# A change to a kernel

A Trainium2 kernel in raw Bass. Each change is traced through the code before it is run; then its result is given, and at the end why.

## The inputs

From the reference program:

~~~python
D_MODEL = 1024
BATCH = 1
SEQ = 512
DEPTH = 1
DA_HEADS = 8
DA_HEAD_DIM = 64
DA_V_DIM = 2 * DA_HEAD_DIM
DA_QK = DA_HEADS * 2 * DA_HEAD_DIM
DA_WIDTH = DA_HEADS * DA_V_DIM
DN_HEADS = 8
DN_KEY_DIM = 128
DN_VAL_DIM = 128
DN_QK = DN_HEADS * DN_KEY_DIM
DN_WIDTH = DN_HEADS * DN_VAL_DIM
DN_CONV = 4
DN_CHUNK = 64
MEM_LEN = 256
CA_HEADS = 4
CA_HEAD_DIM = 256
CA_WIDTH = CA_HEADS * CA_HEAD_DIM
N_BRANCH = 3
BRANCH_WIDTH = 1024
D_FF = 4 * D_MODEL
REL_BUCKETS = 32
REL_MAX_EXACT = 16
REL_MAX_DIST = 128
Q_BLOCK = 128
EPS = 1e-6
IN_SPLITS = (DA_QK, DA_QK, DA_WIDTH,
             DN_QK, DN_QK, DN_WIDTH, DN_WIDTH,
             DN_HEADS, DN_HEADS,
             CA_WIDTH,
             N_BRANCH * D_MODEL)
IN_WIDTH = sum(IN_SPLITS)
SPLIT_IDX = tuple(int(i) for i in np.cumsum(IN_SPLITS)[:-1])
kernel_name = "hybrid_diffattn_gdn_memxattn_gated_merge"
_drawn_inputs = setup_inputs
def setup_inputs(seed: int = 0) -> dict:
    key = jax.random.key(seed)
    ks = jax.random.split(key, 24)
    nrm = jax.random.normal
    f32 = jnp.float32
    return {
        "x": nrm(ks[0], (BATCH, SEQ, D_MODEL), f32),
        "mem": nrm(ks[1], (BATCH, MEM_LEN, D_MODEL), f32),
        "rel_bias": 0.5 * nrm(ks[2], (REL_BUCKETS, DA_HEADS), f32),
        "w_in": nrm(ks[3], (DEPTH, D_MODEL, IN_WIDTH), f32) * D_MODEL ** -0.5,
        "conv_w": nrm(ks[4], (DEPTH, DN_CONV, 2 * DN_QK + DN_WIDTH), f32) * DN_CONV ** -0.5,
        "dn_a_log": jnp.log(jax.random.uniform(ks[5], (DEPTH, DN_HEADS), f32, 1.0, 16.0)),
        "dn_dt_bias": 0.1 * nrm(ks[6], (DEPTH, DN_HEADS), f32),
        "dn_norm_g": 1.0 + 0.1 * nrm(ks[7], (DEPTH, DN_VAL_DIM), f32),
        "da_lambda": 0.1 * nrm(ks[8], (DEPTH, 4, DA_HEAD_DIM), f32),
        "da_subln_g": 1.0 + 0.1 * nrm(ks[9], (DEPTH, DA_V_DIM), f32),
        "mem_norm_g": 1.0 + 0.1 * nrm(ks[10], (DEPTH, D_MODEL), f32),
        "w_mem_kv": nrm(ks[11], (DEPTH, D_MODEL, 2 * CA_WIDTH), f32) * D_MODEL ** -0.5,
        "w_branch": nrm(ks[12], (DEPTH, N_BRANCH, BRANCH_WIDTH, D_MODEL), f32) * BRANCH_WIDTH ** -0.5,
        "w_out": nrm(ks[13], (DEPTH, D_MODEL, D_MODEL), f32) * D_MODEL ** -0.5,
        "ln_mix_pre": 1.0 + 0.1 * nrm(ks[14], (DEPTH, D_MODEL), f32),
        "ln_mix_post": 1.0 + 0.1 * nrm(ks[15], (DEPTH, D_MODEL), f32),
        "ln_ff_pre": 1.0 + 0.1 * nrm(ks[16], (DEPTH, D_MODEL), f32),
        "ln_ff_post": 1.0 + 0.1 * nrm(ks[17], (DEPTH, D_MODEL), f32),
        "w_ff1": nrm(ks[18], (DEPTH, D_MODEL, D_FF), f32) * D_MODEL ** -0.5,
        "w_ff2": nrm(ks[19], (DEPTH, D_FF, D_MODEL), f32) * D_FF ** -0.5,
    }
def setup_inputs(seed=0):
    import zlib
    import numpy as np
    out = dict(_drawn_inputs(seed))
    spreads = {}
    factors = {'dn_dt_bias': 36.675,
     'mem_norm_g': 4.746,
     'dn_a_log': 3.177,
     'dn_norm_g': 4.55,
     'da_subln_g': 2.768}
    for name, (base, spread) in spreads.items():
        noise = np.random.default_rng([zlib.crc32(name.encode()), seed]).standard_normal(out[name].shape)
        drawn = base * np.exp(spread * noise) if base else spread * noise
        out[name] = __import__('jax').numpy.asarray(drawn.astype(out[name].dtype))
    for name, factor in factors.items():
        out[name] = (out[name] * factor).astype(out[name].dtype)
    return out
~~~

## The kernel

This version passes the check below. Parts that the changes do not touch are left out, as marked.

~~~python
import math
from contextlib import ExitStack
import numpy as np
import concourse.bass as bass
from concourse import mybir
F32 = mybir.dt.float32
F32R = mybir.dt.float32r
I32 = mybir.dt.int32
ALU = mybir.AluOpType
ACT = mybir.ActivationFunctionType
AX_X = mybir.AxisListType.X
P = 128
D = 1024
S = 512
KT = D // P
ST = S // P
# ... lines 17 to 19 left out
HA, DA = 8, 64
HB = 8
HC = 4
EPS = 1e-6
LAM_INIT = 0.8 - 0.6 * math.exp(-0.3 * 0)
BUCKETS, MAX_EXACT, MAX_DIST = 32, 16, 128
SPAN = 3 * P
# ... lines 27 to 39 left out
PC_LAM = PC_DTB + HB
PC_POST = PC_LAM + 4 * DA
NPAR = PC_POST + 2 * KT
# ... lines 43 to 96 left out
    tiles = []
# ... lines 98 to 161 left out
    last = {t: ("PE", "main", t) + parts[t][-1] for t in range(n_mix)}
# ... lines 163 to 215 left out
        after = scalar_before(s)
# ... lines 217 to 225 left out
        mm = ("PE", "delta", i)
# ... lines 227 to 318 left out
    tiles, need_free = mixing_tiles()
# ... lines 320 to 323 left out
    tiles = list(tiles)
# ... lines 325 to 341 left out
def view(ap, dims, offset=0):
    return bass.AP(tensor=ap.tensor, offset=ap.offset + offset, ap=[list(ap.ap[0])] + [list(d) for d in dims])
# ... lines 344 to 347 left out
def flat(ap3):
    return ap3.rearrange("p a b -> p (a b)")
def build(nc, weights, x, mem, w_ba, params, consts, onehot, relb, post_g, y_dram, gate_dram, f_dram, frep_dram, out):
    TILES, N_MIX, ORDER_OF, NEED_FREE = plan_tiles()
    NT = len(TILES)
    ATTN, DELTA = attn_steps(), delta_steps()
# ... lines 354 to 356 left out
    dA, dD, dP = counts(DELTA, "A"), counts(DELTA, "D"), counts(DELTA, "P")
# ... lines 358 to 367 left out
    with ExitStack() as ctx:
        def sem(name):
            return ctx.enter_context(nc.semaphore(name))
        def sb_in(c):
            return lambda name, shape, dt=F32: c.enter_context(nc.sbuf_tensor(name, shape, dt))
        sb = sb_in(ctx)
        acc = ctx.enter_context(nc.psum_tensor("acc", [P, 2, 512], F32))
        ps_a = ctx.enter_context(nc.psum_tensor("ps_a", [P, 3, 512], F32))
        ps_d = ctx.enter_context(nc.psum_tensor("ps_d", [P, 3, 512], F32))
        side = [ps_a, ps_d]
        sml = sb("sml", [P, 160])
# ... lines 379 to 383 left out
        ones = sb("ones", [P, P])
        par = sb("par", [P, NPAR])
        smd = sb("smd", [P, 96])
        ident = cst[:, C_ID, :]
# ... lines 388 to 408 left out
        first = ExitStack()
# ... lines 410 to 420 left out
        U, SCR, K, KB, V, TF, XB, LT, TT = (B[n] for n in names)
# ... lines 422 to 426 left out
        WT, O = SCR, LT
# ... lines 428 to 482 left out
        sl = sb_in(late)
        mx_hi = sl("mx_hi", [P, KT, S], F32R)
        mx_lo = sl("mx_lo", [P, KT, S], F32R)
# ... lines 486 to 493 left out
        sl = sb_in(late)
        h_lo = sl("h_lo", [P, 2 * KT, S], F32R)
        h1 = sl("h1", [P, ST, D])
        post = sl("post", [P, D])
        f_T = sl("f_T", [P, KT, S])
        part = ExitStack()
        rows = sb_in(part)("rows", [P, 2, D])
# ... lines 501 to 512 stand in the diff
        wx_lo = sl("wx_lo", [P, WIDE - SPL, KT, P], F32R)
        late.close()
        ld = [sem(f"ld{i}") for i in range(RAW)]
        hi_ready = sem("hi_ready")
        lo_ready = sem("lo_ready")
        tile_used = sem("tile_used")
# ... lines 519 to 559 left out
        d_dve = sem("d_dve")
# ... lines 561 to 577 left out
        gated = sem("gated")
        merged = sem("merged")
# ... lines 580 to 590 stand in the diff
        gp_mm = sem("gp_mm")
        gp_sb = sem("gp_sb")
        gp_out = sem("gp_out")
        hg_ok = sem("hg_ok")
        ss2 = sem("ss2")
        rs2 = sem("rs2")
        n2n = sem("n2n")
# ... lines 598 to 604 stand in the diff
        hl_ok = sem("hl_ok")
        f_ev = sem("f_ev")
        o_done = sem("o_done")
        block = ctx.enter_context(nc.Block())
        g_parts = par[:, PC_LAM:PC_LAM + 2 * HB * ST].rearrange("p (a b) -> p a b", a=2)
        LAMS, LAME, NLAM = smd[:, 2:4], smd[:, 4:6], smd[:, 6:7]
        relb_sb = sml[0:BUCKETS, 32:32 + HA]
        both = sml[0:4 * HB, 40:40 + 2 * HB]
# ... lines 613 to 617 left out
        N_BR = 3 * KT
# ... lines 619 to 637 left out
        LATE = []
# ... lines 639 to 642 left out
        L_F1 = [32, 64]
        L_F2 = [48, 80]
# ... lines 645 to 650 left out
        def hi_of_tile(t):
            return w_hi[:, slot[t]] if slot[t] < SPL else wx_hi[:, slot[t] - SPL]
        def lo_of_tile(t):
            return w_lo[:, slot[t]] if slot[t] < SPL else wx_lo[:, slot[t] - SPL]
# ... lines 655 to 659 left out
        def tiles_of(n):
            return LATE[n][1] if n < len(LATE) else NT
        EXP_KINDS = ("cs", "as0", "as1")
        def small_out(bank, rows=slice(0, P)):
            return ps_d[rows, bank, 0:256].rearrange("p (a b) -> p a b", b=QB)
        def mid_out(bank, rows):
            return ps_d[rows, bank].rearrange("p (a b) -> p a b", b=P // 2)
        def conv_out(kind, h):
            return conv_v[:, h % 2] if kind == "dv" else conv_qk[:, h // 2 % 2, ("dq", "dk").index(kind), h % 2]
        def by_block(kind, p):
            return flat(conv_qk[:, p % 2, ("dq", "dk").index(kind)]).rearrange("p (m s) -> p m s", s=P)
        def row_parts(j):
# ... lines 672 to 685 stand in the diff
            return 2 * half + q // KT, q % KT
        def f2_done(engine, g, i):
            if i < ST - 1:
                engine.wait_ge(f2_mm, (ST - 1) * g + i + 1)
            else:
# ... lines 691 to 707 stand in the diff
            return ap.rearrange("p (a b) -> p a b", b=P)
        @block.sync
        def _(sp):
# ... lines 711 to 714 left out
            sp.dma_start(par[:], params).then_inc(in_par, 16)
            def load(t):
                if t < NT:
                    if t >= RAW:
                        sp.wait_ge(lo_ready, t - RAW + 1)
                    r = t - N_MIX
# ... lines 721 to 726 stand in the diff
                        src = weights[t]
                    sp.dma_start(w_raw[:, t % RAW], src).then_inc(ld[t % RAW], 16)
# ... lines 729 to 737 left out
            def bias(step):
                if step == 0:
                    sp.wait_ge(f_sb, 1)
                    sp.dma_start(f_dram, f_row).then_inc(f_out, 16)
                elif step == 1:
                    sp.wait_ge(f_out, 16)
                    sp.dma_start(frep_dram, bass.AP(tensor=f_dram.tensor, offset=f_dram.offset,
                                                    ap=[[SPAN, HA], [0, P], [1, SPAN]])).then_inc(f_rep, 16)
                elif step == 2:
# ... lines 747 to 752 stand in the diff
                else:
                    sp.wait_ge(g_out, 16 * KT)
                    sp.wait_ge(a_mm, len(ATTN))
                sp.dma_start(g_in[:, r % 2], gate_dram[LATE[r][0][1]]).then_inc(gin[r % 2], 16)
            def store_gate(t):
                sp.wait_ge(gs_ready, n_gate[t] + 1)
                sp.dma_start(gate_dram[TILES[t][1]], gate_st[:]).then_inc(g_out, 16)
            def store_attn(i):
                kind, h = ATTN[i]
                sp.wait_ge(a_act, aA[i + 1])
                if kind == "cv":
                    sp.dma_start(y_dram[2, :, 2 * h:2 * h + 2], y_st[:]).then_inc(y_out, 16)
# ... lines 765 to 781 left out
            for r, (tile, t0, k) in enumerate(LATE):
                if r < N_BR:
                    load(t0 + RAW + 1)
                if r == 0:
                    sp.wait_ge(yb_out, 16 * (HB // 2))
                    sp.wait_ge(g_out, 16 * len(gate_tiles))
                    sp.wait_ge(tile_used, N_MIX)
                    sp.wait_ge(acc_free, N_MIX)
                if r < N_BR:
                    b, m = r // KT, r % KT
                    if r < 2 * KT:
                        sp.wait_ge(yl_ready, KT + max(r - 1, 0))
# ... lines 794 to 799 stand in the diff
                    for t in range(t0 + RAW + 1, t0 + RAW + WIDE):
                        load(t)
                    sp.dma_start(h1[:], x.rearrange("(t p) d -> p t d", p=P)).then_inc(in_h1, 16)
# ... lines 803 to 817 stand in the diff
                    sp.dma_start(out[i * P:(i + 1) * P, c * 512:(c + 1) * 512],
                                 h1[:, i, c * 512:(c + 1) * 512]).then_inc(o_done, 16)
            sp.wait_ge(o_done, 32 * ST)
        @block.gpsimd
        def _(pool):
            nc.gpsimd.memset(ones[:], 1.0).then_inc(ones_set, 1)
# ... lines 824 to 858 left out
            def y_lo_tile(b, kk):
                pool.wait_ge(yh_ready, b * KT + kk + 1)
                src = y_raw[:, kk % 2] if b else y_st[:, kk % 2]
                nc.gpsimd.tensor_tensor(y_lo[b][:, kk], src, y_hi[b][:, kk].bitcast(F32),
# ... lines 863 to 865 left out
                nc.gpsimd.tensor_scalar(gate_st[:], gate_st[:], 0.5, 0.5, ALU.mult, ALU.add).then_inc(gs_ready, 1)
# ... lines 867 to 892 stand in the diff
                    nc.gpsimd.tensor_tensor(h_lo[:, f % 16], sq[:, f % 2], h_hi[:, f % 16].bitcast(F32),
                                            ALU.subtract).then_inc(hl_ok, 1)
        @block.scalar
        def _(act):
            def split_hi(t):
                if t < NT:
                    act.wait_ge(ld[t % RAW], 16 * (t // RAW + 1))
                    if ahead[t] is not None:
                        act.wait_ge(tile_used, ahead[t] + 1)
                    nc.scalar.copy(hi_of_tile(t), w_raw[:, t % RAW]).then_inc(hi_ready, 1)
            def square(j):
# ... lines 904 to 909 left out
                nc.scalar.activation(p_a_scr, x_tok[:, j] if j < ST else m_tok[:, j - ST], ACT.Square,
                                     accum_out=sml[:, j:j + 1]).then_inc(su_sq, 1)
# ... lines 912 to 940 left out
            def evacuate(t):
                kind, j = TILES[t]
                bank = acc[:, t % 2]
# ... lines 944 to 988 left out
            def attn(i):
# ... lines 990 to 1010 left out
                elif kind in ("as0", "as1"):
                    act.wait_ge(a_max, n_max[i + 1])
                    for n, (m, q, col) in enumerate(score_parts[kind], score_cols[kind].start):
                        w = (q + 1) * P
                        last = nc.scalar.activation(p_a[:, m, pack_of[q]:pack_of[q] + w],
                                                    flat(ps_a[:])[:, col:col + w], ACT.Exp,
                                                    bias=nbs[:, n:n + 1], scale=SC_A,
                                                    accum_out=sma[:, 4 * m + q:4 * m + q + 1])
# ... lines 1019 to 1024 left out
            def delta(i):
# ... lines 1026 to 1055 left out
                else:
                    dst = {"dU": U, "dW": WT}[kind]
                    last = nc.scalar.copy(flat(dst[:]), two(ps_d))
                last.then_inc(d_act, 1)
            def decay():
                act.wait_ge(g_mm, 1)
                for m, dst in enumerate((e_in, e_tail, e_all)):
                    last = nc.scalar.activation(flat(dst[:]), ps_d[:, 2, m * 32:(m + 1) * 32], ACT.Exp)
                last.then_inc(g_exp, 1)
            def ba_copy():
                act.wait_ge(ba_rows, 1)
                nc.scalar.copy(ba_T[0:4 * HB], ps_a[0:4 * HB, 2]).then_inc(ba_sb, 1)
            act_work = {"evac": evacuate, "hi": split_hi, "fin": finish, "delta": delta, "attn": attn, "decay": decay,
                        "ba": ba_copy, "beta": beta_and_decay, "bias": bias_values,
# ... lines 1070 to 1091 stand in the diff
                    act.wait_ge(ss2, i)
                nc.scalar.activation(junk[:], h1[:, i], ACT.Square, accum_out=sml[:, 100 + i:101 + i]).then_inc(ss2, 1)
            def scale_row(i):
                act.wait_ge(hg_ok, i + 1)
                act.wait_ge(rs2, i // 2 + 1)
                nc.scalar.mul(rows[:, i % 2], rows[:, i % 2], sml[:, 108 + i:109 + i]).then_inc(n2n, 1)
            def row_hi2(i):
                act.wait_ge(tr2, i + 1)
# ... lines 1100 to 1136 stand in the diff
                    if g < 2:
                        f2_done(act, g, i)
                        nc.scalar.copy(f_tok[:, i, cols], F2_BANKS[g % 2 if g < 2 else 1 - g % 2][i]).then_inc(f_ev, 1)
                    else:
                        n = ST * (g - 2) + i
                        act.wait_ge(f_ev, ST * g + i + 1)
                        if n >= 2:
                            act.wait_ge(f2_sq, n - 1)
# ... lines 1145 to 1160 stand in the diff
                    take_f2(f2_place(r)[0])
        @block.vector
        def _(dve):
            n_own = [0]
            def link(ins):
                n_own[0] += 1
                ins.then_inc(vch, 1)
                dve.wait_ge(vch, n_own[0])
# ... lines 1169 to 1180 left out
            def split_lo(t):
                if t < NT:
                    dve.wait_ge(hi_ready, t + 1)
                    V_.tensor_tensor(lo_of_tile(t), w_raw[:, t % RAW], hi_of_tile(t).bitcast(F32),
                                     ALU.subtract).then_inc(lo_ready, 1)
            def rms_of_two(j, last_to=None):
                v, r, tm = sml[:, j:j + 2], sml[:, 8 + j:10 + j], sml[:, 16 + j:18 + j]
# ... lines 1188 to 1357 left out
            def delta(i):
# ... lines 1359 to 1425 left out
                last.then_inc(d_dve, 1)
# ... lines 1427 to 1431 left out
            dve_work = {"lo": split_lo, "conv": conv, "fin": finish, "delta": delta, "max": attn, "scale": attn_scale,
# ... lines 1433 to 1436 left out
            def y_hi_tile(n):
                dve.wait_ge(y_in[n % 2], 16 * (n // 2 + 1))
# ... lines 1439 to 1459 stand in the diff
                link(V_.tensor_scalar(v, v, 1.0 / D, EPS, ALU.mult, ALU.add))
                rsqrt(r, v, tm, last_to=rs2)
            def row_lo2(i):
                dve.wait_ge(n2h, i + 1)
                c = slice(i * P, (i + 1) * P)
                V_.tensor_tensor(n2_lo[:, :, c], blocks(two(back(i))), n2_hi[:, :, c].bitcast(F32),
                                 ALU.subtract).then_inc(n2l, 1)
            def add_f2(g, i):
                f2_done(dve, g, i)
                part = f_tok[:, i, g % 2 * 512:g % 2 * 512 + 512]
                return V_.tensor_tensor(part, part, F2_BANKS[1 - g % 2][i], ALU.add).then_inc(f_ev, 1)
            def last_rows(i):
                add_f2(3, i)
                v, r, tm = sml[:, 96 + i:97 + i], sml[:, 116 + i:117 + i], sml[:, 120 + i:121 + i]
# ... lines 1474 to 1479 left out
                for c, part in enumerate((f_tok[:, i, 0:512], relu[:, i % 2])):
                    to = h1[:, i, c * 512:(c + 1) * 512]
                    V_.scalar_tensor_tensor(out=to, in0=part, scalar=r, in1=to,
                                            op0=ALU.mult, op1=ALU.add).then_inc(h1_ok, 1)
            for r, (tile, t0, k) in enumerate(LATE):
                if 1 <= r <= 2 * KT:
                    y_hi_tile(r - 1)
                bank = result_bank(r)
                if r < N_BR:
                    b, m = r // KT, r % KT
                    dve.wait_ge(tile_used, tiles_of(r + 1))
                    dve.wait_ge(gin[r % 2], 16 * (r // 2 + 1))
                    if b == 0:
                        V_.tensor_tensor(mix_acc[:, m], bank, g_in[:, r % 2], ALU.mult).then_inc(gated, 1)
                    else:
                        V_.tensor_tensor(g_tmp[:], bank, g_in[:, r % 2], ALU.mult).then_inc(gated, 1)
                        dve.wait_ge(gated, r + 1)
                        ins = V_.tensor_tensor(mix_acc[:, m], mix_acc[:, m], g_tmp[:], ALU.add)
                        link(ins)
                        if b == 2:
# ... lines 1500 to 1532 stand in the diff
                    f = tile[1]
                    dve.wait_ge(tile_used, tiles_of(r + 1))
                    if f >= 2:
                        dve.wait_ge(sq_ok, f - 1)
                    V_.tensor_scalar(relu[:, f % 2], bank, 0.0, None, ALU.max).then_inc(relu_ok, 1)
# ... lines 1538 to 1541 left out
                elif tile[0] == "f2":
                    for t in split_after(r):
                        split_lo(t)
                    g, kp = f2_place(r)
# ... lines 1546 to 1558 left out
        def _(pe):
            mm = nc.tensor.matmul
            def transpose_rows(j):
# ... lines 1562 to 1567 left out
                src = x_tok[:, j] if j < ST else m_tok[:, j - ST]
# ... lines 1569 to 1572 left out
            def beta_and_decay_rows():
                pe.wait_ge(ba_split, 1)
                dst = ps_a[0:4 * HB, 2]
# ... lines 1576 to 1602 left out
            def weight_tile(bank, t, ks, hi_of, lo_of, start, stop, k_wait=None):
                for k in ks:
                    if k_wait is not None:
                        k_wait(k)
                    wh, wl = hi_of_tile(t)[:, k], lo_of_tile(t)[:, k]
                    mm(bank, wh, hi_of(k), start=start and k == 0, stop=False)
                    mm(bank, wh, lo_of(k), start=False, stop=False)
                    last = mm(bank, wl, hi_of(k), start=False, stop=stop and k == KT - 1)
                return last
# ... lines 1612 to 1796 left out
            def decay():
# ... lines 1798 to 1800 left out
                for m, w in enumerate((cst[:, C_UPTO, :], cst[:, C_AFTER, :], ones[:])):
                    last = mm(ps_d[:, 2, m * 32:(m + 1) * 32], w, flat(gdec[:]), start=True, stop=True)
                last.then_inc(g_mm, 1)
            pe_work = {"main": main_part, "delta": delta, "attn": attn, "rows": transpose_rows, "decay": decay,
# ... lines 1805 to 1837 stand in the diff
                bank = result_bank(L_F1[0] + j)[:, cols]
                pe.wait_ge(lo_ready, t + 1)
                if j == 0:
                    pe.wait_ge(n2h, 2 * c + 2)
                    high_high(bank, t, lambda k: n2_hi[:, k, cols])
                    low_high(bank, t, lambda k: n2_hi[:, k, cols])
                    pe.wait_ge(n2l, 2 * c + 2)
                    last = high_low(bank, t, lambda k: n2_lo[:, k, cols])
                else:
                    last = weight_tile(bank, t, range(KT), lambda k: n2_hi[:, k, cols],
                                       lambda k: n2_lo[:, k, cols], True, True)
                if c == 1:
# ... lines 1850 to 1891 stand in the diff
                t, kb = LATE[L_F2[g // 2] + KT * (g % 2) + kp][1], 2 * kp + j
                high, low = h_hi[:, kb, i * P:(i + 1) * P], h_lo[:, kb, i * P:(i + 1) * P]
                wh, wl = (view(flat(w), [[2 * P, 4], [1, P]], j * P) for w in (hi_of_tile(t), lo_of_tile(t)))
                to = blocks(banks[i])
                mm(to, high, wh, start=kb == 0, stop=False)
                mm(to, low, wh, start=False, stop=False)
                return mm(to, high, wl, start=False, stop=kb == 2 * KT - 1)
            def f2_tile(r):
                g, kp = f2_place(r)
# ... lines 1901 to 1911 stand in the diff
                    for j in range(2):
                        if g % 2 == 0:
                            pe.wait_ge(hl_ok, 16 * (g // 2) + 2 * kp + j + 1)
                        for i in range(ST):
                            last = f2_part(g, kp, j, i, banks)
                    last.then_inc(tile_used, 1)
                else:
                    if g % 2 == 0:
                        pe.wait_ge(hl_ok, 16 * (g // 2) + 16)
                    for i in range(ST):
                        for j in range(2):
                            last = f2_part(g, kp, j, i, banks)
                        last.then_inc(f2_mm if i < ST - 1 else tile_used, 1)
            def f2_last_tiles(r):
                g, kp = f2_place(r)
                banks = F2_BANKS[1 - g % 2]
                for i in range(ST):
                    for n in range(F2_LAST):
                        if i == 0:
                            pe.wait_ge(lo_ready, LATE[r + n][1] + 1)
# ... lines 1932 to 1935 left out
                    else:
                        last.then_inc(tile_used, F2_LAST)
            for r, (tile, t0, k) in enumerate(LATE):
                bank = acc[:, r % 2] if r < L_F1[1] else ps_a[:, r % 2]
                if tile[0] == "f2":
                    if r == NT - N_MIX - F2_LAST:
                        f2_last_tiles(r)
# ... lines 1943 to 1959 stand in the diff
                    pe.wait_ge(f_ev, ST)
                if tile[0] == "br":
                    b = r // KT
# ... lines 1963 to 1972 stand in the diff
                weight_tile(bank, t0, range(KT), hi_of, lo_of, True, True, k_wait).then_inc(tile_used, 1)
# ... lines 1974 to 1995 left out
def kernel(**inputs):
# ... lines 1997 to 2016 left out
    tiles = plan_tiles()[0]
    weights = np.empty((len(tiles), P, KT, P), np.float32)
    for n, (kind, j) in enumerate(tiles):
        weights[n] = block_of(kind, j).reshape(KT, P, P).transpose(1, 0, 2)
# ... lines 2021 to 2041 left out
    y_dram = nc.dram_tensor("y_scratch", (3, P, KT, S), F32, kind="Internal").ap()
    gate_dram = nc.dram_tensor("gate_scratch", (3 * KT, P, S), F32, kind="Internal").ap()
    f_dram = nc.dram_tensor("bias_scratch", (HA, SPAN), F32, kind="Internal").ap()
# ... lines 2045 to 2049 left out
~~~

## The check

Each version is built for the chip and then run in the instruction-level simulator with its race detector on. The run must end, and the outputs must be finite and agree with the reference within bounds. A version can fail by a data race, a semaphore race, a deadlock, NaN or inf, wrong values, a read of memory that it has not written, or a refusal by the build. The simulator fills memory that was never written with NaN and refuses most reads of bytes that still belong to an earlier tile.

## Change 1, to the kernel above

~~~diff
--- before.py
+++ after.py
@@ -501,12 +501,13 @@
         part.close()
         relu = sl("relu", [P, 2, S])
         sq = sl("sq", [P, 2, S])
-        ssum = sl("ssum", [P, S])
         sqs = sl("sqs", [P, 2, S])
         n2_hi = sl("n2_hi", [P, KT, S], F32R)
         n2_lo = sl("n2_lo", [P, KT, S], F32R)
         part = ExitStack()
         junk = sb_in(part)("junk", [P, D])
+        mix_gain = sb_in(part)("mix_gain", [P, D])
+        gain_rows = sb_in(part)("gain_rows", [2 * KT, P])
         part.close()
         h_hi = sl("h_hi", [P, 2 * KT, S], F32R)
         wx_hi = sl("wx_hi", [P, WIDE - SPL, KT, P], F32R)
@@ -580,11 +581,8 @@
         mxh_ready = sem("mxh_ready")
         mxl_ready = sem("mxl_ready")
         o_ev = sem("o_ev")
-        sqs_ok = sem("sqs_ok")
-        sqs_sum = sem("sqs_sum")
-        out_half = sem("out_half")
-        ss_mm = sem("ss_mm")
-        tr_f = sem("tr_f")
+        o_mm = sem("o_mm")
+        o_sq = sem("o_sq")
         h1_ok = sem("h1_ok")
         f2_mm = sem("f2_mm")
         f2_sq = sem("f2_sq")
@@ -598,7 +596,7 @@
         tr2 = sem("tr2")
         n2h = sem("n2h")
         n2l = sem("n2l")
-        in_h1, in_post = sem("in_h1"), sem("in_post")
+        in_h1, in_post, in_gain = sem("in_h1"), sem("in_post"), sem("in_gain")
         relu_ok = sem("relu_ok")
         sq_ok = sem("sq_ok")
         hh_ok = sem("hh_ok")
@@ -672,14 +670,11 @@
             if j < ST:
                 return n_hi[:, :, j * P:(j + 1) * P], n_lo[:, :, j * P:(j + 1) * P]
             return m_hi[:, :, (j - ST) * P:(j - ST + 1) * P], m_lo[:, :, (j - ST) * P:(j - ST + 1) * P]
-        H, HF = 5, 4
+        HF = 4
         HALF = (slice(0, S // 2), slice(S // 2, S))
-        OUT_PARTS = ([(m, slice(0, S)) for m in range(KT - H)] + [(m, HALF[0]) for m in range(KT - H, KT)]
-                     + [(m, HALF[1]) for m in range(KT - H, KT)])
-        sums_before = [sum(0 < m < KT - 1 for m, _ in OUT_PARTS[:e]) for e in range(len(OUT_PARTS) + 1)]
-        SUMS = (0, sums_before[-1])
         F2_BANKS = ((ps_a[:, 0], ps_a[:, 1], ps_a[:, 2], ps_d[:, 0]), (ps_d[:, 1], ps_d[:, 2], acc[:, 0], acc[:, 1]))
         F2_LAST = 4
+        N_G0 = KT // 2
         def f2_place(r):
             half = r >= L_F2[1]
             q = r - L_F2[half]
@@ -691,17 +686,19 @@
                 engine.wait_ge(tile_used, LATE[L_F2[g // 2]][1] + KT * (g % 2 + 1))
         f_tok = flat(f_T[:]).rearrange("p (i d) -> p i d", i=ST)
         f2_sums = sml[:, 144:152].rearrange("p (c i) -> p c i", c=2)
-        row_gain = y_dram[0, 0, 0, 0:P]
+        o_sums = sml[:, 152:160].rearrange("p (c i) -> p c i", c=2)
+        def token_done(engine, g, i):
+            if i < ST - 1:
+                engine.wait_ge(o_mm, (ST - 1) * g + i + 1)
+            else:
+                engine.wait_ge(tile_used, LATE[N_BR][1] + N_G0 * (g + 1))
         def result_bank(r):
             if r >= L_F1[1]:
                 return ps_a[:, r % 2]
-            if r == N_BR + KT - 1:
-                return ps_a[:, 2]
             if L_F1[0] <= r < L_F1[0] + HF:
-                return (ps_d[:, 2], ps_a[:, 2], acc[:, 0], acc[:, 1])[r - L_F1[0]]
+                return (ps_a[:, 2], ps_d[:, 2], acc[:, 0], acc[:, 1])[r - L_F1[0]]
             return acc[:, r % 2]
-        trio = [ps_a, ps_d, acc]
-        from_f, back = (lambda i: trio[i % 3]), (lambda i: trio[(0, 1, 1, 0)[i]])
+        back = lambda i: side[i % 2]
         def two(ps):
             return flat(ps[:])[:, 0:1024]
         def blocks(ap):
@@ -721,6 +718,11 @@
                     if r >= L_F2[0] and TILES[t][0] == "f2":
                         g, kp = f2_place(r)
                         first = weights[LATE[L_F2[g // 2]][1] + kp // 4 * KT + g % 2 * 4, :, 2 * (kp % 4)]
+                        src = bass.AP(tensor=first.tensor, offset=first.offset,
+                                      ap=[[KT * P, P], [P * KT * P, 4], [1, 2 * P]])
+                    elif TILES[t][0] == "out":
+                        g, kp = divmod(TILES[t][1], N_G0)
+                        first = weights[LATE[N_BR][1] + 4 * g, :, 2 * kp]
                         src = bass.AP(tensor=first.tensor, offset=first.offset,
                                       ap=[[KT * P, P], [P * KT * P, 4], [1, 2 * P]])
                     else:
@@ -747,6 +749,8 @@
                     sp.wait_ge(f_rep, 16)
                     sp.dma_start(strip[:], bass.AP(tensor=frep_dram.tensor, offset=frep_dram.offset + P - 1,
                                                    ap=[[SPAN - 1, P], [P * SPAN, HA], [1, 2 * P]])).then_inc(strip_in, 16)
+            def gain_of(n):
+                return bass.AP(tensor=f_dram.tensor, offset=f_dram.offset + n * D, ap=[[0, P], [1, D]])
             def load_gate(r):
                 if r >= 2:
                     sp.wait_ge(gated, r - 1)
@@ -794,6 +798,13 @@
                         sp.dma_start(y_raw[:, r % 2], y_dram[BR[b + 1], :, m]).then_inc(y_in[r % 2], 16)
                     if r >= 2:
                         load_gate(r)
+                    if r == 7:
+                        sp.wait_ge(gp_sb, 1)
+                        sp.dma_start(bass.AP(tensor=f_dram.tensor, offset=f_dram.offset, ap=[[P, 2 * KT], [1, P]]),
+                                     gain_rows[:]).then_inc(gp_out, 16)
+                    if r == 9:
+                        sp.wait_ge(gp_out, 16)
+                        sp.dma_start(mix_gain[:], gain_of(0)).then_inc(in_gain, 16)
                 if r == N_BR:
                     sp.wait_ge(tile_used, tiles_of(N_BR))
                     sp.wait_ge(mxl_ready, KT)
@@ -803,15 +814,9 @@
                     sp.dma_start(post[:], post_g).then_inc(in_post, 16)
                 elif r > N_BR:
                     load(t0 + RAW + WIDE - 1)
-                if r == L_F2[0] + 1:
-                    sp.wait_ge(gp_sb, 1)
-                    sp.dma_start(bass.AP(tensor=row_gain.tensor, offset=row_gain.offset, ap=[[P, KT], [1, P]]),
-                                 ssum[0:KT, 0:P]).then_inc(gp_out, 16)
                 if r == L_F2[0] + 3:
-                    sp.wait_ge(gp_out, 16)
                     sp.wait_ge(hg_ok, ST)
-                    sp.dma_start(post[:], bass.AP(tensor=row_gain.tensor, offset=row_gain.offset,
-                                                  ap=[[0, P], [1, D]])).then_inc(in_post, 16)
+                    sp.dma_start(post[:], gain_of(1)).then_inc(in_post, 16)
             for i in range(ST):
                 for c in range(2):
                     sp.wait_ge(h1_ok, ST + 2 * i + c + 1)
@@ -867,26 +872,23 @@
             pool_work = {"gate": scale_gate, "delta": delta, "pre": lambda kk: y_lo_tile(0, kk)}
             for kind, n in ORDER_OF["POOL"]:
                 pool_work[kind](n)
-            def sum_out(e):
-                m, cols = OUT_PARTS[e]
-                if 0 < m < KT - 1:
-                    pool.wait_ge(sqs_ok, e + 1)
-                    if sums_before[e]:
-                        pool.wait_ge(sqs_sum, sums_before[e])
-                    nc.gpsimd.tensor_tensor(ssum[:, cols], ssum[:, cols], sqs[:, m % 2, cols], ALU.add).then_inc(sqs_sum, 1)
+            def gain_row(i):
+                pool.wait_ge(in_post, 16)
+                if i >= 2:
+                    pool.wait_ge(tr2, i - 1)
+                pool.wait_ge(h1_ok, i + 1)
+                nc.gpsimd.tensor_tensor(rows[:, i % 2], h1[:, i], post[:], ALU.mult).then_inc(hg_ok, 1)
             for r, (tile, t0, k) in enumerate(LATE):
                 if 1 <= r <= 2 * KT:
                     y_lo_tile(1 + (r - 1) // KT, (r - 1) % KT)
-                if r == N_BR + KT - H:
-                    for e in range(KT - H, len(OUT_PARTS)):
-                        sum_out(e)
+                if r == N_BR + N_G0:
+                    for i in range(ST):
+                        gain_row(i)
                 if r < N_BR and r // KT == 2:
                     m = r % KT
                     pool.wait_ge(mxh_ready, m + 1)
                     nc.gpsimd.tensor_tensor(mx_lo[:, m], mix_acc[:, m], mx_hi[:, m].bitcast(F32),
                                             ALU.subtract).then_inc(mxl_ready, 1)
-                if tile[0] == "out" and tile[1] < KT - H:
-                    sum_out(tile[1])
                 if tile[0] == "f1":
                     f = tile[1]
                     pool.wait_ge(hh_ok, f + 1)
@@ -1070,22 +1072,16 @@
                         "rows": row_hi}
             for kind, *n in ORDER_OF["ACT"]:
                 act_work[kind](*n)
-            def out_part(e):
-                m, cols = OUT_PARTS[e]
-                first_half = KT - H <= e < KT
-                if first_half:
-                    act.wait_ge(out_half, e - (KT - H) + 1)
-                else:
-                    act.wait_ge(tile_used, tiles_of(N_BR + m + 1))
-                if m == 0:
-                    act.wait_ge(mxl_ready, KT)
-                if m > 2:
-                    last = max(i for i in range(e) if OUT_PARTS[i][0] == m - 2
-                               and OUT_PARTS[i][1].start <= cols.start and cols.stop <= OUT_PARTS[i][1].stop)
-                    act.wait_ge(sqs_sum, sums_before[last + 1])
-                bank = result_bank(N_BR + m)[:, cols]
-                nc.scalar.activation(sqs[:, m % 2, cols] if m else ssum[:], bank, ACT.Square).then_inc(sqs_ok, 1)
-                nc.scalar.mul(f_T[:, m, cols], bank, par[:, PC_POST + m:PC_POST + m + 1]).then_inc(o_ev, 1)
+            def gain_row_copy():
+                act.wait_ge(gp_mm, 1)
+                nc.scalar.copy(gain_rows[:], ps_d[0:2 * KT, 0, 0:P]).then_inc(gp_sb, 1)
+            def square_out(g, i):
+                n = ST * g + i
+                token_done(act, g, i)
+                if n >= 2:
+                    act.wait_ge(o_sq, n - 1)
+                nc.scalar.activation(sqs[:, n % 2], F2_BANKS[g][i], ACT.Square,
+                                     accum_out=o_sums[:, g, i:i + 1]).then_inc(o_sq, 1)
             def square_row(i):
                 act.wait_ge(h1_ok, i + 1)
                 if i:
@@ -1100,37 +1096,31 @@
                 nc.scalar.copy(n2_hi[:, :, i * P:(i + 1) * P], blocks(two(back(i)))).then_inc(n2h, 1)
             T_F1 = LATE[L_F1[0]][1]
             def between():
-                for e in range(KT - H, KT + 1):
-                    out_part(e)
-                split_hi(T_F1)
-                out_part(KT + 1)
+                for i in range(2):
+                    square_out(1, i)
                 for i in range(2):
                     square_row(i)
-                out_part(KT + 2)
-                split_hi(T_F1 + 1)
+                square_out(1, 2)
                 for i in range(2):
                     scale_row(i)
-                split_hi(T_F1 + 2)
-                for e in range(KT + 3, len(OUT_PARTS)):
-                    out_part(e)
+                square_out(1, 3)
                 for i in range(2):
                     row_hi2(i)
-                split_hi(T_F1 + 3)
+                split_hi(T_F1 + 1)
+                split_hi(T_F1 + 2)
                 for i in range(2, ST):
                     square_row(i)
-                split_hi(T_F1 + 4)
+                split_hi(T_F1 + 3)
                 for i in range(2, ST):
                     scale_row(i)
                 for i in range(2, ST):
                     row_hi2(i)
+                split_hi(T_F1 + 4)
             def square_hidden(f):
                 act.wait_ge(relu_ok, f + 1)
                 if f >= 2:
                     act.wait_ge(hl_ok, f - 1)
                 nc.scalar.activation(sq[:, f % 2], relu[:, f % 2], ACT.Square).then_inc(sq_ok, 1)
-            def post_gain():
-                act.wait_ge(gp_mm, 1)
-                nc.scalar.copy(ssum[0:KT, 0:P], ps_d[0:KT, 1, 0:P]).then_inc(gp_sb, 1)
             def take_f2(g):
                 cols = slice(g % 2 * 512, g % 2 * 512 + 512)
                 for i in range(ST):
@@ -1145,16 +1135,16 @@
                         nc.scalar.activation(sqs[:, n % 2], f_tok[:, i, cols], ACT.Square,
                                              accum_out=f2_sums[:, g % 2, i:i + 1]).then_inc(f2_sq, 1)
             for r, (tile, t0, k) in enumerate(LATE):
-                if tile[0] == "out":
-                    if tile[1] < KT - H:
-                        out_part(tile[1])
-                    elif tile[1] == KT - H:
-                        between()
+                if r == 4:
+                    gain_row_copy()
+                if r == N_BR + N_G0 - 1:
+                    for i in range(ST):
+                        square_out(0, i)
+                if r == N_BR + N_G0:
+                    between()
                 elif tile[0] == "f1":
                     square_hidden(tile[1])
-                if r == L_F2[0]:
-                    post_gain()
-                if not (tile[0] == "out" and tile[1] >= KT - H):
+                if not N_BR + N_G0 <= r < N_BR + KT:
                     for t in split_after(r):
                         split_hi(t)
                 if tile[0] == "f2" and f2_place(r)[1] == KT - 1:
@@ -1439,21 +1429,21 @@
                 if n == KT:
                     dve.wait_ge(tile_used, tiles_of(KT))
                 V_.tensor_copy(y_hi[1 + n // KT][:, n % KT], y_raw[:, n % 2]).then_inc(yh_ready, 1)
-            def rms_of_f(n, i, cnt, sums):
-                v, r, tm = sml[:, 96 + i:96 + i + cnt], sml[:, 116 + i:116 + i + cnt], sml[:, 120 + i:120 + i + cnt]
-                dve.wait_ge(ss_mm, n)
-                link(V_.tensor_scalar(v, sums[:, i:i + cnt], 1.0 / D, EPS, ALU.mult, ALU.add))
+            def gain_out(g, i):
+                cols = slice(g * 512, g * 512 + 512)
+                dve.wait_ge(in_gain, 16)
+                token_done(dve, g, i)
+                V_.tensor_tensor(f_tok[:, i, cols], F2_BANKS[g][i], mix_gain[:, cols], ALU.mult).then_inc(o_ev, 1)
+            def rms_of_out(i):
+                v, r, tm = sml[:, 96 + i:98 + i], sml[:, 116 + i:118 + i], sml[:, 120 + i:122 + i]
+                dve.wait_ge(o_sq, ST + i + 2)
+                link(V_.tensor_tensor(v, o_sums[:, 0, i:i + 2], o_sums[:, 1, i:i + 2], ALU.add))
+                link(V_.tensor_scalar(v, v, 1.0 / D, EPS, ALU.mult, ALU.add))
                 rsqrt(r, v, tm)
-            def norm_row(u, i):
-                dve.wait_ge(tr_f, u * ST + i + 1)
-                V_.scalar_tensor_tensor(out=h1[:, i], in0=two(from_f(i)), scalar=sml[:, 116 + i:117 + i],
+            def norm_row(i):
+                dve.wait_ge(o_ev, ST + i + 1)
+                V_.scalar_tensor_tensor(out=h1[:, i], in0=f_tok[:, i], scalar=sml[:, 116 + i:117 + i],
                                         in1=h1[:, i], op0=ALU.mult, op1=ALU.add).then_inc(h1_ok, 1)
-            def gain_row(i):
-                dve.wait_ge(in_post, 16)
-                if i >= 2:
-                    dve.wait_ge(tr2, i - 1)
-                dve.wait_ge(h1_ok, i + 1)
-                V_.tensor_tensor(rows[:, i % 2], h1[:, i], post[:], ALU.mult).then_inc(hg_ok, 1)
             def rms_of_rows(j):
                 v, r, tm = sml[:, 100 + 2 * j:102 + 2 * j], sml[:, 108 + 2 * j:110 + 2 * j], sml[:, 124:126]
                 dve.wait_ge(ss2, 2 * j + 2)
@@ -1500,33 +1490,35 @@
                             V_.tensor_copy(mx_hi[:, m], mix_acc[:, m]).then_inc(mxh_ready, 1)
                     for t in split_after(r):
                         split_lo(t)
-                elif tile[0] == "out" and tile[1] < KT - H:
+                elif N_BR <= r < N_BR + N_G0:
+                    if r == N_BR + N_G0 - 1:
+                        for i in range(ST):
+                            gain_out(0, i)
                     for t in split_after(r):
                         split_lo(t)
-                elif r == N_BR + KT - H:
+                elif r == N_BR + N_G0:
                     T_F1 = LATE[L_F1[0]][1]
-                    rms_of_f(1, 0, 2, ps_d[:, 2])
+                    gain_out(1, 0)
+                    gain_out(1, 1)
+                    rms_of_out(0)
                     dve.wait_ge(in_h1, 16)
                     for i in range(2):
-                        norm_row(0, i)
-                    for i in range(2):
-                        gain_row(i)
+                        norm_row(i)
+                    gain_out(1, 2)
                     rms_of_rows(0)
-                    split_lo(T_F1)
-                    split_lo(T_F1 + 1)
-                    split_lo(T_F1 + 2)
+                    gain_out(1, 3)
+                    rms_of_out(2)
                     for i in range(2):
                         row_lo2(i)
-                    rms_of_f(2, 2, 2, ps_a[:, 2])
-                    norm_row(0, 2)
-                    norm_row(0, 3)
+                    split_lo(T_F1 + 1)
                     for i in range(2, ST):
-                        gain_row(i)
+                        norm_row(i)
+                    split_lo(T_F1 + 2)
                     rms_of_rows(1)
                     split_lo(T_F1 + 3)
-                    split_lo(T_F1 + 4)
                     for i in range(2, ST):
                         row_lo2(i)
+                    split_lo(T_F1 + 4)
                 elif tile[0] == "out":
                     pass
                 elif tile[0] == "f1":
@@ -1805,33 +1797,47 @@
                        "ba_rows": beta_and_decay_rows, "ba": beta_and_decay, "bias": bias_values}
             for kind, *n in ORDER_OF["PE"]:
                 pe_work[kind](*n)
-            def sum_over_partitions(tiles, dst):
-                for i in tiles:
-                    c = slice(i * P, (i + 1) * P)
-                    mm(dst[:, i:i + 1], ssum[:, c], ones[:, 0:1], start=True, stop=False)
-                    last = mm(dst[:, i:i + 1], sqs[:, (KT - 1) % 2, c], ones[:, 0:1], start=False, stop=True)
-                last.then_inc(ss_mm, 1)
-            def transpose_f(u, i):
-                if i == 3:
-                    pe.wait_ge(h1_ok, u * ST + 1)
-                for m in range(KT):
-                    last = nc.tensor.transpose(from_f(i)[:, m // 4, (m % 4) * P:(m % 4 + 1) * P],
-                                               f_T[:, m, i * P:(i + 1) * P], ident)
-                last.then_inc(tr_f, 1)
-            def out_half_tile(c, m):
-                t = LATE[N_BR + m][1]
-                cols = HALF[c]
-                if c == 0:
-                    pe.wait_ge(lo_ready, t + 1)
-                    if m < KT - 1:
-                        pe.wait_ge(o_ev, m - 1)
-                elif m < KT - H + 2 or m == KT - 1:
-                    pe.wait_ge(o_ev, min(m + 3, KT))
+            def gain_transpose():
+                pe.wait_ge(d_dve, dD[-1])
+                nc.tensor.transpose(ps_d[0:2 * KT, 0, 0:P], par[:, PC_POST:PC_POST + 2 * KT], ident).then_inc(gp_mm, 1)
+            def out_part(n, j, i):
+                g, kp = divmod(n, N_G0)
+                t, kb = LATE[N_BR + n][1], 2 * kp + j
+                high, low = mx_hi[:, kb, i * P:(i + 1) * P], mx_lo[:, kb, i * P:(i + 1) * P]
+                wh, wl = (view(flat(w), [[2 * P, 4], [1, P]], j * P) for w in (hi_of_tile(t), lo_of_tile(t)))
+                to = blocks(F2_BANKS[g][i])
+                mm(to, high, wh, start=kb == 0, stop=False)
+                mm(to, low, wh, start=False, stop=False)
+                return mm(to, high, wl, start=False, stop=kb == KT - 1)
+            def out_tile(n):
+                pe.wait_ge(lo_ready, LATE[N_BR + n][1] + 1)
+                if n == 0:
+                    pe.wait_ge(gp_sb, 1)
+                if n < N_G0 - 1:
+                    for j in range(2):
+                        pe.wait_ge(mxl_ready, 2 * n + j + 1)
+                        for i in range(ST):
+                            last = out_part(n, j, i)
+                    last.then_inc(tile_used, 1)
                 else:
-                    pe.wait_ge(o_ev, m - 2 + H + 1)
-                last = weight_tile(result_bank(N_BR + m)[:, cols], t, range(KT), lambda k: mx_hi[:, k, cols],
-                                   lambda k: mx_lo[:, k, cols], True, True)
-                last.then_inc(tile_used if c else out_half, 1)
+                    pe.wait_ge(mxl_ready, KT)
+                    for i in range(ST):
+                        for j in range(2):
+                            last = out_part(n, j, i)
+                        last.then_inc(o_mm if i < ST - 1 else tile_used, 1)
+            def out_last_tiles():
+                for i in range(ST):
+                    if i == 2:
+                        pe.wait_ge(gated, N_BR)
+                    for n in range(N_G0, KT):
+                        if i == 0:
+                            pe.wait_ge(lo_ready, LATE[N_BR + n][1] + 1)
+                        for j in range(2):
+                            last = out_part(n, j, i)
+                    if i < ST - 1:
+                        last.then_inc(o_mm, 1)
+                    else:
+                        last.then_inc(tile_used, KT - N_G0)
             def first_f1_half(c, j):
                 t = LATE[L_F1[0]][1] + j
                 cols = HALF[c]
@@ -1850,42 +1856,26 @@
                     last.then_inc(tile_used, 1)
             def row_back(i):
                 pe.wait_ge(n2n, i + 1)
-                pe.wait_ge(h1_ok, {0: 1, 1: 2, 2: 2, 3: 4}[i])
-                if i == 2:
-                    pe.wait_ge(n2l, 2)
+                if i < 2:
+                    pe.wait_ge(o_ev, ST + 1)
+                    pe.wait_ge(o_sq, ST + 1)
+                else:
+                    pe.wait_ge(n2l, i - 1)
                 for m in range(KT):
                     last = nc.tensor.transpose(back(i)[:, m // 4, (m % 4) * P:(m % 4 + 1) * P],
                                                rows[:, i % 2, m * P:(m + 1) * P], ident)
                 last.then_inc(tr2, 1)
             def between():
-                M0 = KT - H
-                for m in range(M0, KT):
-                    out_half_tile(0, m)
-                out_half_tile(1, M0)
-                pe.wait_ge(o_ev, KT)
-                transpose_f(0, 0)
-                pe.wait_ge(sqs_sum, sums_before[KT])
-                pe.wait_ge(sqs_ok, KT)
-                sum_over_partitions((0, 1), ps_d[:, 2])
-                transpose_f(0, 1)
-                for m in range(M0 + 1, KT):
-                    out_half_tile(1, m)
+                out_last_tiles()
                 row_back(0)
                 row_back(1)
-                pe.wait_ge(o_ev, len(OUT_PARTS))
-                transpose_f(0, 2)
-                pe.wait_ge(sqs_sum, sums_before[-1])
-                pe.wait_ge(sqs_ok, len(OUT_PARTS))
-                sum_over_partitions((2, 3), ps_a[:, 2])
-                pe.wait_ge(n2l, 1)
-                transpose_f(0, 3)
-                first_f1_half(0, 0)
-                pe.wait_ge(h1_ok, 3)
-                first_f1_half(0, 1)
-                first_f1_half(0, 2)
-                row_back(2)
-                first_f1_half(0, 3)
-                row_back(3)
+                for j in range(HF):
+                    pe.wait_ge(o_ev, (3, 6, 7, 8)[j])
+                    pe.wait_ge(o_sq, (3, 6, 7, 8)[j])
+                    if j == HF - 1:
+                        row_back(2)
+                        row_back(3)
+                    first_f1_half(0, j)
                 for j in range(HF):
                     first_f1_half(1, j)
             def f2_part(g, kp, j, i, banks):
@@ -1901,11 +1891,7 @@
                 banks = F2_BANKS[g % 2 if g < 2 else 1 - g % 2]
                 if kp == 0:
                     pe.wait_ge(relu_ok, 16 * (g // 2 + 1))
-                    if g == 0:
-                        nc.tensor.transpose(ps_d[0:KT, 1, 0:P], par[:, PC_POST + KT:PC_POST + 2 * KT], ident).then_inc(gp_mm, 1)
-                    elif g == 1:
-                        pe.wait_ge(gp_sb, 1)
-                    else:
+                    if g > 1:
                         pe.wait_ge(f_ev, ST * (g - 1))
                 pe.wait_ge(lo_ready, LATE[r][1] + 1)
                 if kp < KT - 1:
@@ -1943,17 +1929,20 @@
                     elif r < NT - N_MIX - F2_LAST:
                         f2_tile(r)
                     continue
-                if N_BR + KT - H <= r < L_F1[0] + HF:
-                    if r == N_BR + KT - H:
+                if N_BR <= r < N_BR + N_G0:
+                    out_tile(r - N_BR)
+                    continue
+                if N_BR + N_G0 <= r < L_F1[0] + HF:
+                    if r == N_BR + N_G0:
                         between()
                     continue
+                if r == 4:
+                    gain_transpose()
                 k_wait = None
                 if r < 2:
                     pe.wait_ge(acc_free, N_MIX - 1 + r)
                 elif r - 2 < N_BR:
                     pe.wait_ge(gated, r - 1)
-                elif r - 2 < N_BR + KT:
-                    pe.wait_ge(o_ev, r - 1 - N_BR)
                 elif LATE[r - 2][0][0] == "f1":
                     pe.wait_ge(relu_ok, LATE[r - 2][0][1] + 1)
                 else:
@@ -1963,10 +1952,6 @@
                     hi_of, lo_of = (lambda k, b=b: y_hi[b][:, k]), (lambda k, b=b: y_lo[b][:, k])
                     if r % KT == 0:
                         k_wait = lambda k, b=b: pe.wait_ge(yl_ready, KT * b + k + 1)
-                elif tile[0] == "out":
-                    hi_of, lo_of = (lambda k: mx_hi[:, k]), (lambda k: mx_lo[:, k])
-                    if r == N_BR:
-                        k_wait = lambda k: pe.wait_ge(mxl_ready, k + 1)
                 else:
                     hi_of, lo_of = (lambda k: n2_hi[:, k]), (lambda k: n2_lo[:, k])
                 pe.wait_ge(lo_ready, t0 + 1)
~~~

### Trace

1. Inventory, in diff order.
- SBUF: `ssum` goes (2 KiB); `mix_gain` [P, D] and `gain_rows` [16, P] join `junk` in `part`, under `h_hi`.
- Semaphores: `sqs_ok`, `sqs_sum`, `out_half`, `ss_mm`, `tr_f` go; `o_mm`, `o_sq`, `in_gain` come.
- Helpers: `OUT_PARTS` goes; `N_G0` = 4, `o_sums` = `sml[:, 152:160]` and `token_done` come. `result_bank` swaps the first f1 banks, and `back` becomes `side[i % 2]`.
- SP: out tiles are gathered as four blocks of 2P; gains travel through `f_dram` at r = 7 and 9.
- Pool: `sum_out` is replaced by `gain_row`.
- ACT: `gain_row_copy`, `square_out`, a new `between`.
- DVE: `gain_out`, `rms_of_out`, a new `norm_row` and order.
- PE: `gain_transpose`, `out_part`, `out_tile`, `out_last_tiles`, new `row_back` waits.

2. Weight layout. For out tile 5, `divmod(5, 4)` gives g = 1, kp = 1. The source starts at `weights[base + 4, :, 2]` and takes four column blocks, each with k = 2 and 3 contiguous. In SBUF, block m', half j sits at 256m' + 128j, which is `view(flat(w), [[2 * P, 4], [1, P]], j * P)`. `kb = 2 * kp + j` is 2 or 3. The product has tokens on partitions and columns 512g + 128m' + c. The f2 source uses the same form. Layout agrees.

3. Accumulation. Each of the eight (g, i) pairs has its own bank from `F2_BANKS`. kb = 0 starts and kb = 7 stops, each covering the full bank, so no group clears another's written bits. `out_part` reads `mx_lo[:, kb]` after `mxl_ready, 2 * n + j + 1`, or KT for n = 3. Pool's increment follows `mxh_ready`, so the high half is covered too.

4. Gain path. `gain_transpose` turns [128, 16] into `ps_d[0:16, 0, 0:P]` after `d_dve, dD[-1]`. ACT waits `gp_mm` and copies; SP waits `gp_sb`, writes 2048 elements of the 3072 in `f_dram`, waits `gp_out`, then loads `mix_gain`. The earlier reader of `f_dram` finished before SP passed `sp.wait_ge(f_rep, 16)`. Row m of the transpose is gain 128m to 128m + 127, so `gain_of(0)` is the mixing gain and `gain_of(1)` the second one. PE rewrites ps_d bank 0 only after `pe.wait_ge(gp_sb, 1)`.

5. Could r = 4 lock ACT against PE? ACT blocks on `gp_mm`, which PE issues before its own r = 4 product. PE's tiles through r = 3 need splits issued earlier, provided the hidden `split_after` runs ahead. SP's wait at r = 7 follows the loads needed for r = 4. No cycle shows.

6. Does early use of `mix_gain` and `gain_rows` overlap branch buffers? From the base of the second late group: `h_lo` 32, `h1` 48, `post` 52, `f_T` 68, `relu` 72, `sq` 76, `sqs` 80, `n2_hi` 96, `n2_lo` 112, `junk` 116, `mix_gain` 120 KiB. Lines 486 to 493 and the placement of `y_hi` and `y_lo` are left out, so this overlap cannot be decided. It stays a risk. The later overlap with `h_hi` is ordered: the last gain read gives `o_ev` 8, PE waits for 8 before f1 tile 3, and full hidden results follow that.

7. Counts. `o_mm` gets three increments per g; token 3 uses `tile_used` at base + 4 or base + 8. `last.then_inc(tile_used, KT - N_G0)` adds four, so base + 8 is exact. For `square_out`, n = 2 waits `o_sq` 1 and n = 7 waits 6, so the two `sqs` halves are safe. `rms_of_out(0)` waits 6, covering (1,0) and (1,1); `rms_of_out(2)` waits 8.

8. PE overwrites after group 0 and group 1.
- `out_last_tiles` i = 0 and 1 use ps_d banks 1 and 2; their delta readers are behind `d_dve`. i = 2 uses acc after `gated, N_BR`, which also covers acc bank 1.
- `row_back(0)` takes ps_a 0 and 1, and `row_back(1)` takes ps_d 0 and 1. Their last readers are (0,0), (0,1), (0,3), (1,0). Both `o_ev` and `o_sq` at 5 close these.
- f1 halves take ps_a 2, ps_d 2, acc 0, acc 1 with waits 3, 6, 7, 8: readers (0,2), (1,1), (1,2), (1,3). Exact.
- `row_back(2)` and `row_back(3)` wait `n2l` 1 and 2, after the low split of the same banks.
- f2 group 0 reuses ps_a 0 and 1 after `n2l` 4, reached in `first_f1_half(1, 0)`. The removed `gp_sb` wait at g = 1 guarded a transpose that is gone.

9. Schedule of splits. Formerly five out positions skipped `split_after` and `between` did T_F1 to T_F1+4. Now four skip and four are done by hand, T_F1+1 to T_F1+4, so r = N_BR + 3 should supply T_F1; `split_after` itself is unseen. ACT splits T_F1+1 after `square_out(1, 3)`, when all out tiles are used. PE's first halves consume T_F1+1 and T_F1+2 before `row_back(2)` and `row_back(3)`. `row_back(2)` waits for scale of row 2, which waits `hg_ok` and `rs2`; neither waits for a later PE event. ACT and DVE run splits +1, +2, +3, +4 in the same order. No cycle.

10. Row normalisation. `norm_row(i)` waits `o_ev` ST + i + 1; DVE's increments are in order, so both halves of `f_tok[:, i]` have landed. Pool's `gain_row` waits `h1_ok`, `in_post`, and for i = 2 `tr2` 1, which frees `rows[:, 0]`. All its operands are SBUF, legal for GpSimd. The second `post` load waits `hg_ok, ST`. `f_T` and `sqs` are first written after PE passed `mxl_ready, KT`, so the branch data are finished.

11. Do ACT and DVE meet on one bank? `square_out(0, 0)` and `gain_out(0, 0)` both read ps_a bank 0 after `o_mm` 1, and no wait separates them. The Trainium skill's PSUM page says that even two reads of one bank and quadrant by different engines collide on hardware. As memory accesses, neither writes, so no value depends on their order. Whether the race detector counts read with read is not shown. This remains open, as the strongest candidate for B.

12. Arithmetic. The sum of squares is taken before the gain, both 512-column halves are added, divided by D with EPS, and `h1` receives gain × r × out. `o_sums` ends at column 160, the width of `sml`; no printed line uses columns 152 to 159.

13. Weighing. Layout, counts and overwrites agree. The riskiest write is `row_back(1)` into ps_d 0 and 1, closed by `pe.wait_ge(o_ev, ST + 1)` with its `o_sq` twin. The remaining doubts are the paired PSUM reads and the unseen placement of `mix_gain`; either would appear as B. A pass is the likelier forecast.

Verdict before the run: it passes the check (chance of passing: 69 in 100).

### Result

The version failed with a data race.

~~~text
PsumBankConflict: PSUM bank conflict (core 0): Activation READ(ps_a) and the earlier DVE READ(ps_a) both use PSUM bank 2, partitions 0-31, and nothing orders them: the earlier instruction is DVE instruction #1035 and engine Activation is only synchronized with DVE instructions through #1031.
Prior Instruction I-4539 : DVE TensorTensor wait:S[o_mm]>=1 out=[dt.float32@f_T_set:[[4096, 128], [1, 512]]] in=[dt.float32@ps_a_set:[[1536, 128], [1, 512]], dt.float32@mix_gain_set:[[1024, 128], [1, 512]]] op=AluOpType.mult  update:S[o_ev]++1
Current Instruction I-2175 : ACT Activation wait:S[o_mm]>=1 out=[dt.float32@sqs_set:[[1024, 128], [1, 512]], dt.float32@sml_set+152:[[160, 128], [1, 1]]] in=[dt.float32@ps_a_set:[[1536, 128], [1, 512]], 0, 1, 0] func=ActivationFunctionType.Square  update:S[o_sq]++1
~~~

## Trying a fix

Step 11 found it: `square_out(0, 0)` (Activation, `I-2175`) and `gain_out(0, 0)` (DVE, `I-4539`) both read `ps_a` after only `o_mm` 1. All eight pairs share it. A repair must order each pair; the square can wait for the matching `o_ev`.

~~~diff
--- before.py
+++ after.py
@@ -1079,4 +1079,5 @@
                 n = ST * g + i
                 token_done(act, g, i)
+                act.wait_ge(o_ev, n + 1)
                 if n >= 2:
                     act.wait_ge(o_sq, n - 1)
~~~

DVE raises `o_ev` in token order, so `n + 1` covers exactly the matching read, for all eight banks. The new risk is a cycle: the square for token 2 of group 1 needs `gain_out(1, 2)`, which follows `norm_row(1)` and needs only `o_sq` 6. Token 3 needs `rs2` 1, fed by squares issued earlier. No cycle shows. A later fault, hidden behind this first message, is the larger doubt. Chance of passing: 84 in 100.

The patched version passed the check.

The run confirms that `act.wait_ge(o_ev, n + 1)` orders all eight pairs without deadlock; the patched version was not run on a chip. It cures the fault. `square_out(1, 2)` already stood behind `norm_row(0)` and `norm_row(1)`, through the `h1_ok` waits of `square_row(0)` and `square_row(1)`; the patch adds the wait for `gain_out(1, 2)` itself. Two wordings are too narrow: for "after only `o_mm` 1", DVE also waits `in_gain` 16; for "needs only `o_sq` 6", `dve.wait_ge(in_h1, 16)` also stands before `norm_row`.

## Why change 1 failed

The deciding rule comes from the Trainium skill's PSUM page and the message: two engines may not touch one bank and quadrant at once, reads against reads included. Before the change both reads stood in `out_part` on ACT alone, so the rule, which is between two engines, did not apply to them.

A chip would be harmed when the reads overlap: the page measured `PSUM_COLLISION`, status 1004 and mostly wrong read data. This kernel on a chip: not run.

The trace in hindsight. Step 11 found the exact pair and wrote that "no wait separates them". It then left the point open because "Whether the race detector counts read with read is not shown". The run reports the PSUM bank conflict as a data race, and the PSUM page, which the step itself cites, says that two reads collide. Its remark that neither access writes, "so no value depends on their order", holds for plain memory but not here: by that page, colliding readers mostly get wrong data. Step 13 then ranked this unordered pair as a mere doubt.

The printed diff pointed to the answer: the new code puts the square on ACT and the gain on DVE behind one `token_done`.

Step 8 checked only when PE may overwrite a bank after both readers, and its counts 5, 3, 6, 7 and 8 recount correctly. Those waits order PE against each reader and never the readers against each other. The patched version keeps them and adds the wait between the readers.

To carry over. When a change splits the readers of a PSUM bank between ScalarE and VectorE, look for a wait, or a chain of waits, that orders the two readers wherever they touch the same quadrant of the bank. A shared wait on the producing matmul does not order them, and the PSUM page counts read against read as a collision.
